# A change to a kernel

A Trainium2 kernel in Tile. Each change is traced through the code before it is run; then its result is given, and at the end why.

## The inputs

From the reference program:

~~~python
D_MODEL = 1024
BATCH = 1
SEQ = 512
DEPTH = 1
EPS = 1e-6
D_MIX = D_MODEL
HG_HEADS = 4
HG_DK = 128
HG_DV = 128
HG_WIDTH = HG_HEADS * HG_DV
HG_CHUNK = 64
NSA_HEADS = 8
NSA_KV_GROUPS = 2
NSA_HD = 64
NSA_WIDTH = NSA_HEADS * NSA_HD
NSA_KV = NSA_KV_GROUPS * NSA_HD
CMP_BLOCK = 32
CMP_STRIDE = 16
CMP_HIDDEN = 256
SEL_BLOCK = 64
N_SEL = 16
WINDOW = 512
Q_BLOCK = 128
ROPE_THETA = 10000.0
N_EXPERTS = 64
TOP_K = 8
N_GROUPS = 8
TOPK_GROUPS = 4
EXPERT_HIDDEN = 256
SHARED_HIDDEN = 256
ROUTED_SCALE = 2.5
EXPERT_BLOCK = 128
IN_SPLITS = (HG_WIDTH,) * 4 + (NSA_WIDTH,) + (NSA_KV,) * 6 + (3 * NSA_HEADS,)
IN_COLS = 4 * HG_WIDTH + NSA_WIDTH + 6 * NSA_KV + 3 * NSA_HEADS
DEPTH_2 = 2
HEAD_DIM = 64
N_Q_HEADS = 8
N_KV_HEADS = 2
ATTN_WIDTH = N_Q_HEADS * HEAD_DIM
KV_WIDTH = N_KV_HEADS * HEAD_DIM
LRU_HEADS = 4
LRU_WIDTH = LRU_HEADS * HEAD_DIM
CONV_GROUPS = 4
CONV_WIDTH = CONV_GROUPS * HEAD_DIM
MIX_WIDTH = ATTN_WIDTH + LRU_WIDTH + CONV_WIDTH
WINDOW_2 = 128
def setup_inputs(seed=0):
    out = dict(first_inputs(seed))
    for name, value in second_inputs(seed + 1).items():
        if name != "x":
            out[name + "_2"] = value
    return out
def setup_inputs(seed=0):
    import zlib
    import numpy as np
    out = dict(_drawn_inputs(seed))
    spreads = {}
    factors = {'norm1_g': 2.745,
     'hg_norm_g': 5.719,
     'cmp_pos_k': 8.0,
     'cmp_b1_k': 44.363,
     'cmp_b1_v': 43.662,
     'attn_sinks_2': 3.595,
     'lru_gate_a_b_2': 25.472,
     'lru_gate_x_b_2': 8.0,
     'g_final_2': 8.108,
     'cmp_pos_v': 6.705,
     'norm2_g': 3.924}
    for name, (base, spread) in spreads.items():
        noise = np.random.default_rng([zlib.crc32(name.encode()), seed]).standard_normal(out[name].shape)
        drawn = base * np.exp(spread * noise) if base else spread * noise
        out[name] = __import__('jax').numpy.asarray(drawn.astype(out[name].dtype))
    for name, factor in factors.items():
        out[name] = (out[name] * factor).astype(out[name].dtype)
    return out
~~~

## The kernel

This version passes the check below. Parts that the changes do not touch are left out, as marked.

~~~python
from contextlib import nullcontext
import numpy as np
import concourse.bass as bass
import concourse.tile as tile
from concourse import mybir
F32 = mybir.dt.float32
F32R = mybir.dt.float32r
BF = mybir.dt.bfloat16
I32 = mybir.dt.int32
U8 = mybir.dt.uint8
U32 = mybir.dt.uint32
AF = mybir.ActivationFunctionType
OP = mybir.AluOpType
AX = mybir.AxisListType
S = 512
D = 1024
KT = 8
EPS = 1e-6
NEG = -1e30
DNRAW = 3
MXB = 7
NE = 64
FIRST = 3
SLOTS = [128] * FIRST + ([128] * 3 + [120] + [112] + [108] + [104] + [100] * 2 + [96] * 2 + [92] * 2 + [88] * 4 + [84] * 3 +
         [80] * 6 + [76] * 4 + [72] * 3 + [68] * 5 + [64] * 2 + [60] * 4 + [56] * 4 + [52] * 3 + [48] * 2 +
         [44] * 2 + [40] * 3 + [36] * 2 + [28])
HEAVY = 14
_MID = list(range(FIRST + HEAVY, NE - 1))
RANK = (list(range(FIRST)) + [_MID[i // 2] if i % 2 == 0 else _MID[-1 - i // 2] for i in range(len(_MID))]
        + list(range(FIRST, FIRST + HEAVY)) + [NE - 1])
CAP = [SLOTS[r] for r in RANK]
def const_arrays():
    half = 32
    inv = (10000.0 ** (-np.arange(half, dtype=np.float64) / half)).astype(np.float32)
# ... lines 35 to 69 left out
    cpk = np.zeros((128, 270), np.float32)
    cpk[:, 206:270] = np.array(RANK)[None, :]
    cpk[:, 0:128] = np.arange(128)[None, :]
    g = np.arange(8)
    cpk[:, 128:192] = (g[None, :] < g[:, None]).astype(np.float32).reshape(1, 64)
# ... lines 75 to 78 left out
    cpk[:, 192:204] = ids.reshape(128, 12)
    cpk[:, 204] = 512.0 + np.arange(128)
    cpk[:, 205] = -cpk[:, 204]
    cst["cpk"] = cpk
    cst["cap"] = np.broadcast_to(np.array(CAP, np.float32)[None], (128, NE)).copy()
    e = np.arange(NE)
    key = (NE - 1 - e + np.where(e < FIRST, (FIRST - e) << 20, 0)).astype(np.float32)
    kc = np.zeros((NE, NE + 2), np.float32)
    kc[:, :NE] = key[None]
    kc[:, NE] = key
    kc[:, NE + 1] = e
# ... lines 90 to 92 left out
def vec_layout(inputs):
    cols, off = [], 0
    def add(name, a):
# ... lines 96 to 99 left out
        cols.append(a)
# ... lines 101 to 120 left out
class Kern:
# ... lines 122 to 126 left out
    def bank(self, tag):
        return self.ps.tile([128, 512], F32, name="ps_" + tag, tag=tag, bufs=self.banks[tag])
    def after(self, ins):
        return self.tc.issue_after(ins.ins) if ins is not None else nullcontext()
    def mm3(self, ps, ah, al, bh, bl, first, last):
        mm = self.nc.tensor.matmul
        mm(ps, ah, bh, start=first, stop=False)
        mm(ps, ah, bl, start=False, stop=False)
        return mm(ps, al, bh, start=False, stop=last)
    def split(self, src, hi, lo, eng=None):
        self.copied = self.nc.scalar.copy(hi, src)
        self.rest = self.nc.vector.tensor_tensor(lo, src, hi.bitcast(F32), OP.subtract)
    def raw(self):
        return self.wp.tile([128, 2048], F32, name="wraw", tag="wraw", bufs=3)
# ... lines 141 to 146 left out
    def mod_acc(self, src, cact, col0):
        nc = self.nc
        acc = self.m4.tile([128, 1024], F32, name="macc", tag="macc", bufs=3)
        for k in range(8):
            if self.mslots is not None and self.mcount % 6 < 4:
                w = self.mslots[:, self.mcount % 6]
            else:
                w = self.m4.tile([128, 1024], F32, name="mraw", tag="mraw", bufs=2)
            self.mcount += 1
            nc.gpsimd.dma_start(w, src[k * 128:(k + 1) * 128, col0:col0 + 1024])
# ... lines 157 to 165 left out
        ps = self.bank(tag)
# ... lines 167 to 174 left out
    def setup(self):
# ... lines 176 to 186 left out
        self.cpk = cp.tile([128, 334], F32, name="cpk")
# ... lines 188 to 191 left out
    def rstd_cols(self, ss, out, first=None):
        nc = self.nc
        with self.after(first):
            sq = nc.scalar.activation(out, ss, AF.Sqrt, bias=self.eps, scale=1.0 / D)
        nc.vector.reciprocal(out, out)
        return sq
    def phase_a(self):
        nc, p, bp = self.nc, self.p, self.bp
        self.w0 = self.load_w(p["w_in"][0], 512, 256)
        xt = self.ap_.tile([128, 4, D], F32, name="xt", tag="tok")
# ... lines 202 to 205 left out
        acc = self.ppl.tile([128, 2, D], F32, name="acc0", tag="pp")
        for n in range(2):
            for k in range(8):
# ... lines 209 to 211 left out
                w = w2[:, k % 2 * D:k % 2 * D + D]
                self.hold = nc.sync.dma_start(w, p["w_ada"][0, k * 128:(k + 1) * 128, (1 - n) * D:(2 - n) * D])
# ... lines 214 to 220 left out
        for i in range(4):
            nc.scalar.activation(junk[:, 0:D], xt[:, i], AF.Square, accum_out=ss[:, i:i + 1])
# ... lines 223 to 239 left out
        self.hh = self.hp.tile([128, KT, S], F32R, name="hh", tag="hh")
        self.hl = self.hp.tile([128, KT, S], F32R, name="hl", tag="hl")
        bs = self.bank("sc")
        self.ps0 = [self.bank("pj") for _ in range(2)]
        for k in range(KT):
# ... lines 245 to 248 left out
            nc.scalar.activation(self.hh[:, k], h, AF.Identity, bias=b)
            nc.vector.scalar_tensor_tensor(self.hl[:, k], h, b, self.hh[:, k].bitcast(F32), op0=OP.add,
                                           op1=OP.subtract)
        for k in range(KT):
            wh, wl = self.wk(self.w0, k)
            for a in range(2):
                c = slice(a * 128, (a + 1) * 128)
                self.mm3(self.ps0[a], wh[:, c], wl[:, c], self.hh[:, k], self.hl[:, k], k == 0, k == KT - 1)
    def load_w(self, src, c0, n):
        return self.split_w(self.load_raw(src, c0, n), n)
    def load_raw(self, src, c0, n, eng=None):
        w = self.raw()
        wv = w[:, :8 * n].rearrange("p (k c) -> p k c", k=8)
        (eng or self.nc.sync).dma_start(wv, src.rearrange("(k p) c -> p k c", p=128)[:, :, c0:c0 + n])
        return wv
    def split_w(self, wv, n):
        out = []
        for a in range(2):
            hi, lo = self.whl()
            hv = hi[:, :4 * n].rearrange("p (k c) -> p k c", k=4)
            lv = lo[:, :4 * n].rearrange("p (k c) -> p k c", k=4)
            self.split(wv[:, 4 * a:4 * a + 4], hv, lv)
            out.append((hv, lv))
# ... lines 272 to 275 left out
    def fm(self, w, c0, n=128):
        ps = self.bank(self.pj)
        for k in range(KT):
            h, l = self.wk(w, k)
            self.mm3(ps[0:n, :], h[:, c0:c0 + n], l[:, c0:c0 + n], self.hh[:, k], self.hl[:, k], k == 0, k == KT - 1)
        return ps
    def tm(self, w, c0, n, ps, i):
        for k in range(KT):
            h, l = self.wk(w, k)
            t = slice(i * 128, (i + 1) * 128)
            self.mm3(ps, self.hh[:, k, t], self.hl[:, k, t], h[:, c0:c0 + n], l[:, c0:c0 + n], k == 0, k == KT - 1)
# ... lines 287 to 302 left out
    def b_consts(self):
# ... lines 304 to 318 left out
        nc.sync.dma_start(self.cpk[:, 0:270], p["cpk"])
        nc.sync.dma_start(self.cpk[:, 270:334], p["router_bias"][0:1, :].to_broadcast([128, 64]))
# ... lines 321 to 324 left out
    def rope(self, dst, src):
        nc = self.nc
        ps = self.bank("pj")
        nc.tensor.matmul(ps, self.rot, src, start=True, stop=True)
        t1 = self.mid.tile([128, S], F32, name="rt", tag="rt", bufs=1)
        nc.vector.tensor_tensor(t1, src, self.cos, OP.mult)
        nc.vector.tensor_tensor(dst, ps, self.sin, OP.mult)
        nc.vector.tensor_tensor(dst, dst, t1, OP.add)
    def b_mods(self):
        yield from self.mod_sub(0, 0)
        cols, rows = [], []
        for n in (3, 4, 2, 5):
            for v in self.mod_acc(self.p["w_ada"][0], self.cact, n * D):
                if v is None:
                    yield
            if n in (3, 4):
                t = self.cp.tile([128, 8], F32, name=f"mc{n}")
                self.mod_cols(v, t, self.vec("b_ada", n * 8, 8), "sc")
                cols.append(t)
            else:
                self.row_bc(v, n * D, "sc")
                rows.append(v)
# ... lines 347 to 351 left out
    def kv_proj(self, win):
# ... lines 353 to 361 left out
        for b in range(2):
# ... lines 363 to 367 left out
            self.kr.append(k_)
# ... lines 369 to 371 left out
        for i2 in range(2):
            ps = self.bank("pj")
            for ii in range(2):
                self.tm(w, 0, 256, ps[:, ii * 256:(ii + 1) * 256], 2 * i2 + ii)
# ... lines 376 to 380 left out
        ps = self.fm(w, 0, 24)
# ... lines 382 to 384 left out
        ps = self.bank("tr")
# ... lines 386 to 389 left out
    def tok_proj(self, win, dst, c0, fn):
        for c in range(2):
            w = self.load_w(win, c0 + 256 * c, 256)
            for i2 in range(2):
                ps = self.bank("pj")
                for ii in range(2):
                    self.tm(w, 0, 256, ps[:, ii * 256:(ii + 1) * 256], 2 * i2 + ii)
# ... lines 397 to 399 left out
    def phase_b(self):
# ... lines 401 to 454 left out
        oh = [big.tile(F4, F32R, name="oh", tag="big") for _ in range(2)]
# ... lines 456 to 468 left out
        self.hh = self.hp.tile([128, KT, S], F32R, name="h2h", tag="hh")
# ... lines 470 to 479 left out
        for h in range(2):
            for c in range(4):
                w = self.load_w(p["w_out"][0], 256 * c, 256)
                cs = slice(256 * c, 256 * (c + 1))
# ... lines 484 to 510 left out
            for k in range(0, KT, 2):
# ... lines 512 to 517 left out
                for kk in range(2):
# ... lines 519 to 525 left out
                    self.split(t, self.hh[:, k + kk, hs], self.hl[:, k + kk, hs])
                pb = self.bank("pj" if h else "sc")
                for ii in range(2):
                    for kk in range(2):
                        c0 = (2 * ii + kk) * 128
                        nc.tensor.transpose(pb[:, c0:c0 + 128], t2[:, kk * 256 + ii * 128:kk * 256 + ii * 128 + 128],
                                            self.ident)
                nc.scalar.copy(h2[:, :, k * 128:(k + 2) * 128], pb[:].rearrange("p (i c) -> p i c", i=2))
            if h:
# ... lines 535 to 537 left out
                self.lgT = self.m4.tile([128, S], F32, name="lgT", tag="mraw", bufs=2)[0:64]
                nc.scalar.copy(self.lgT, psr[0:64, :])
            for ii in range(2):
                i = 2 * h + ii
                nc.gpsimd.dma_start(self.h2d[i * 128:(i + 1) * 128, :], h2[:, ii])
        self.dump("x1", self.x1[:])
    def compress(self, win):
# ... lines 545 to 548 left out
        for n, nm in enumerate("kv"):
# ... lines 550 to 552 left out
            R = self.m4.tile([128, 16, 2, 32], F32, name="R", tag="macc", bufs=3)
            for g in range(2):
# ... lines 555 to 557 left out
                src = T2.rearrange("p (c j two) -> p j c two", j=8, two=2)
                pe = self.vec("pe_" + nm, 0, 16)
                nc.vector.tensor_tensor(R[:, 0:8, g, 0:31], src[:, :, 0:31, 0],
                                        pe[:, 0:8, None].to_broadcast([128, 8, 31]), OP.add)
                nc.vector.tensor_tensor(R[:, 8:16, g, 0:31], src[:, :, 1:32, 0],
# ... lines 563 to 608 left out
    def hg_inputs(self, win):
# ... lines 610 to 623 left out
        with self.after(self.hold):
# ... lines 625 to 631 left out
    def hg_levels(self):
# ... lines 633 to 639 left out
        def diag_level(li):
            for h in range(4):
                ps = self.bank("tr")
                for i in range(4):
                    t_ = slice(i * 128, (i + 1) * 128)
# ... lines 645 to 652 left out
        for li in range(1, 10):
# ... lines 654 to 679 left out
            for h in range(4):
                th = tv[:, h * hb:(h + 1) * hb]
                qv = QP[:, h].rearrange("p (n two m) -> p n two m", two=2, m=m)
                kv = KS[:, h].rearrange("p (n two m) -> p n two m", two=2, m=m)
                if m == 1:
                    nc.vector.tensor_tensor(qv[:, :, 1, 0], qv[:, :, 1, 0], th[:, :, 0], OP.mult)
                    nc.vector.tensor_tensor(kv[:, :, 0, 0], kv[:, :, 0, 0], th[:, :, 1], OP.mult)
                else:
                    nc.vector.tensor_tensor(qv[:, :, 1], qv[:, :, 1], th[:, :, 0:1].to_broadcast([128, hb, m]), OP.mult)
                    nc.vector.tensor_tensor(kv[:, :, 0], kv[:, :, 0], th[:, :, 1:2].to_broadcast([128, hb, m]), OP.mult)
# ... lines 690 to 727 left out
    def nsa_cmp(self, i, qn):
        nc, mid, bp = self.nc, self.mid, self.bp
        t_ = slice(i * 128, (i + 1) * 128)
# ... lines 731 to 757 left out
    def nsa_att(self, i, g, pct, qr):
        nc, mid, bp = self.nc, self.mid, self.bp
        t_ = slice(i * 128, (i + 1) * 128)
        nk = (i + 1) * 128
        gp = slice(g * 64, (g + 1) * 64)
# ... lines 763 to 797 left out
    def row_bc(self, acc, col0, tag):
        nc = self.nc
        b = self.m4.tile([128, D], F32, name="brow", tag="mraw", bufs=2)
        nc.gpsimd.dma_start(b, self.p["b_ada"][0:1, col0:col0 + 1024].to_broadcast([128, 1024]))
        for a in range(2):
            cs = slice(a * 512, (a + 1) * 512)
            ps = self.bank(tag)
            nc.tensor.matmul(ps, self.ones, acc[:, cs], start=True, stop=True)
            nc.vector.tensor_tensor(acc[:, cs], ps, b[:, cs], OP.add)
    def load_gu(self, gu, n=0, first=None):
        nc = self.nc
        if len(gu.shape) == 3:
            gv = gu.rearrange("o k c -> (o k) c").rearrange("(p k) c -> p k c", p=128)
        else:
            gv = gu.rearrange("(k p) c -> p k c", p=128)
        if n % 4 == 0:
            pieces = []
            for a in range(2):
                w = self.raw() if a or first is None else first
                nc.sync.dma_start(w[:].rearrange("p (k c) -> p k c", k=4), gv[:, 4 * a:4 * a + 4])
                pieces += [w[:, 0:1024], w[:, 1024:2048]]
            return pieces
        tag = ("hh", "hl", "tok")[n % 4 - 1]
        w = (self.ap_ if tag == "tok" else self.hp).tile([128, 4096], F32, name="wbig", tag=tag)
        for a in range(2):
            nc.sync.dma_start(w[:, a * 2048:(a + 1) * 2048].rearrange("p (k c) -> p k c", k=4), gv[:, 4 * a:4 * a + 4])
        return [w[:, b * 1024:(b + 1) * 1024] for b in range(4)]
    def load_dn(self, dn, n=0):
        if len(dn.shape) == 3:
            dv = dn.rearrange("o k c -> (o k) c").rearrange("(p k) c -> p k c", p=128)
        else:
            dv = dn.rearrange("(k p) c -> p k c", p=128)
        w = self.raw() if n % 4 == 0 else self.cpool.tile([128, 2048], F32, name="dnraw", tag="dnraw", bufs=DNRAW)
        self.loaded = self.nc.sync.dma_start(w[:].rearrange("p (k c) -> p k c", k=2), dv)
        return w
    def gu_piece(self, raws, n):
        hi, lo = self.whl()
        self.split(raws[n], hi, lo)
        v = "p (k c) -> p k c"
        return hi[:].rearrange(v, k=2), lo[:].rearrange(v, k=2)
    def dn_piece(self, raws, half):
        hi, lo = self.whl()
        v = "p (k c) -> p k c"
        hv, lv = hi[:].rearrange(v, k=2), lo[:].rearrange(v, k=2)
        src = raws[:].rearrange(v, k=2)[:, :, half * 512:(half + 1) * 512]
        nc = self.nc
        with self.after(self.mark3):
            nc.scalar.copy(hv, src)
        nc.vector.tensor_tensor(lv, src, hv.bitcast(F32), OP.subtract)
        return hv, lv
    def expert_act(self, ps, scale, m, split=None):
        nc, c = self.nc, self.cpool
        s = c.tile([128, 256], F32, name="es", tag="es", bufs=2)[0:m]
        self.silu = nc.scalar.activation(s, ps[0:m, 0:256], AF.Silu)
        a = c.tile([128, 256], F32, name="ea", tag="ea", bufs=2)[0:m]
        self.last = nc.vector.scalar_tensor_tensor(a, s, scale[0:m], ps[0:m, 256:512], op0=OP.mult, op1=OP.mult)
        pst = self.bank("at")
        with self.after(self.mark2):
            for k in range(2):
                nc.tensor.transpose(pst[:, k * 128:k * 128 + m], a[:, k:256:2], self.ident[0:m, 0:m])
        src = pst[:, 0:256].rearrange("p (k t) -> p k t", k=2)[:, :, 0:m]
        if not split:
            af = c.tile([128, 2, 128], F32, name="eaf", tag="eaf", bufs=2)
            self.turned = self.turned[1:] + [nc.scalar.copy(af[:, :, 0:m], src)]
            return af, None, None
        ah = c.tile([128, 2, 128], F32R, name="eah", tag="eaf", bufs=2)
        al = c.tile([128, 2, 128], F32R, name="eal", tag=split)
        self.split(src, ah[:, :, 0:m], al[:, :, 0:m])
        self.turned = self.turned[1:] + [self.copied]
        return None, ah, al
    def shared_up(self, h, banks, tbank, tmp, first=None):
        nc = self.nc
        pss = [self.bank(t) for t in banks]
        for n in range(4):
            with self.tc.issue_after(first) if first is not None and n == 3 else nullcontext():
                gh, gl = self.gu_piece(self.shg, n)
            for ii in range(2):
                t = slice((2 * h + ii) * 128, (2 * h + ii + 1) * 128)
                for j in range(2):
                    k = 2 * n + j
                    self.mm3(pss[ii], self.hh[:, k, t], self.hl[:, k, t], gh[:, j], gl[:, j], k == 0, k == KT - 1)
        ahl = self.m4.tile([128, 2, 2, 2, 128], F32R, name="sha", tag="mraw", bufs=2)
        for ii in range(2):
            s, a = tmp[ii][:, 0:256], tmp[ii][:, 256:512]
            nc.scalar.activation(s, pss[ii][:, 0:256], AF.Silu)
            nc.vector.tensor_tensor(a, s, pss[ii][:, 256:512], OP.mult)
            pst = self.bank(tbank)
            for k in range(2):
                nc.tensor.transpose(pst[:, k * 128:(k + 1) * 128], a[:, k * 128:(k + 1) * 128], self.ident)
            self.split(pst[:, 0:256].rearrange("p (k t) -> p k t", k=2), ahl[:, 0, ii], ahl[:, 1, ii])
        return ahl
    def shared_down(self):
        nc, c = self.nc, self.cpool
        for i in range(4):
            nc.gpsimd.dma_start(self.accd[0][i * 128:(i + 1) * 128, :], self.x1[:, i])
        ys = [self.m4.tile([128, D], F32, name="sy", tag="macc", bufs=3) if i % 2 else
              c.tile([128, D], F32, name="sy", tag="ey", bufs=2) for i in range(4)]
        for half in range(2):
            cs = slice(half * 512, (half + 1) * 512)
            dh, dl = self.dn_piece(self.shd, half)
            for i in range(4):
                ahl = self.sha[i // 2]
                ps = self.bank("dn")
                for k in range(2):
                    self.mm3(ps, ahl[:, 0, i % 2, k], ahl[:, 1, i % 2, k], dh[:, k], dl[:, k], k == 0, k == 1)
                nc.vector.tensor_tensor(ys[i][:, cs], ps, self.g2[:, cs], OP.mult)
                if half:
                    nc.gpsimd.dma_start(self.accd[1][i * 128:(i + 1) * 128, :], ys[i])
    def phase_c(self):
        nc, p, c = self.nc, self.p, self.cpool
        hh, hl = self.hh, self.hl
        accd = [self.dp.tile([S, D], F32, name=f"acc{n}d") for n in range(2)]
        self.mark = self.mark2 = self.mark3 = None
        self.onesb = c.tile([128, 128], BF, name="onesb")
        self.tri = c.tile([128, 128], BF, name="tri")
        self.iob = c.tile([128, 128], BF, name="iob")
        iof, glow, bias = self.cpk[:, 0:128], self.cpk[:, 128:192].rearrange("p (a b) -> p a b", a=8), self.cpk[:, 270:334]
        self.ids = self.cpk[:, 192:204].rearrange("p (i n) -> p i n", i=4)
        self.dmy = self.cpk[:, 204:206]
        nc.vector.memset(self.onesb, 1.0)
        nc.vector.tensor_scalar(self.tri, iof, self.ids[:, 0, 0:1], None, op0=OP.is_gt)
        nc.vector.tensor_copy(self.iob, iof)
        key = c.tile([NE, NE + 2], F32, name="key")
        nc.sync.dma_start(key, p["key"])
        self.cap = c.tile([128, NE], F32, name="cap")
        nc.sync.dma_start(self.cap, p["cap"])
        self.accd = accd
        self.ring = []
        for n in range(4):
            r = c.tile([128, D], F32, name=f"ring{n}", tag="ring", bufs=4)
            nc.vector.memset(r, 0.0)
            self.ring.append(r)
        psl = self.bank("tr")
        for i in range(4):
            nc.tensor.transpose(psl[:, i * 64:(i + 1) * 64], self.lgT[:, i * 128:(i + 1) * 128], self.ident[0:64, 0:64])
        E4 = [128, 4, 64]
        def t4(name, dt=F32):
            return c.tile(E4, dt, name=name, tag=name)
        def f(t_):
            return t_[:].rearrange("p i e -> p (i e)")
        sco = t4("sco")
        sig = nc.scalar.activation(f(sco), psl[:, 0:256], AF.Sigmoid)
        cho = t4("cho")
        nc.vector.tensor_tensor(cho, sco, bias[:, None, :].to_broadcast(E4), OP.add)
        t8 = c.tile([128, 32, 8], F32, name="t8", tag="es", bufs=2)
        for n in range(32):
            nc.vector.max(t8[:, n], f(cho)[:, n * 8:(n + 1) * 8])
# ... lines 945 to 951 left out
        nc.vector.tensor_tensor(ce, other, own, OP.is_equal)
# ... lines 953 to 958 left out
        nc.vector.tensor_scalar(pen, gm, 1e30, -1e30, op0=OP.mult, op1=OP.add)
        mk = t4("mk")
        v8 = "p i (g e) -> p (i g) e"
        gmf = gm[:].rearrange("p i g -> p (i g)")[:, :, None].to_broadcast([128, 32, 8])
        penf = pen[:].rearrange("p i g -> p (i g)")[:, :, None].to_broadcast([128, 32, 8])
        nc.vector.tensor_tensor(mk[:].rearrange(v8, g=8), cho[:].rearrange(v8, g=8), gmf, OP.mult)
        nc.vector.tensor_tensor(mk[:].rearrange(v8, g=8), mk[:].rearrange(v8, g=8), penf, OP.add)
        m8 = c.tile([128, 4, 8], F32, name="m8")
        sel = t4("sel")
        for i in range(4):
            nc.vector.max(m8[:, i], mk[:, i])
            nc.vector.match_replace(sel[:, i], m8[:, i], mk[:, i], -3e38)
        nc.vector.tensor_scalar(f(sel), f(sel), -3e38, None, op0=OP.is_equal)
        selb = t4("selb", BF)
        nc.vector.tensor_copy(f(selb), f(sel))
        wt = t4("wt")
        nc.vector.tensor_tensor(f(wt), f(sco), f(sel), OP.mult)
        den = c.tile([128, 4], F32, name="den")
        nc.vector.tensor_reduce(den, wt, AX.X, OP.add)
        nc.vector.reciprocal(den, den)
        for i in range(4):
            nc.vector.tensor_scalar(wt[:, i], wt[:, i], den[:, i:i + 1], 2.5, op0=OP.mult, op1=OP.mult)
        self.widx = c.tile([128, NE], F32, name="widx")
        self.iidx = c.tile([128, NE], I32, name="iidx")
        pos0, RH0 = self.positions(sel, selb, FIRST), self.columns(wt, cho, FIRST)
# ... lines 984 to 986 left out
        self.sha.append(self.shared_up(1, ("gu", "gu"), "gu", [c.tile([128, 512], F32, name="ssa", tag="th", bufs=2)
# ... lines 988 to 991 left out
        for j in range(4):
            nc.tensor.matmul(cps[0:NE, 0:64], self.onesb[:, 0:NE], selb[:, j], start=j == 0, stop=j == 3)
        cpc = self.bank("at")
        for j in range(4):
            nc.tensor.matmul(cpc[0:NE, 0:1], selb[:, j], self.onesb[:, 0:1], start=j == 0, stop=j == 3)
        ccol = c.tile([NE, 2], F32, name="ccol")
        nc.vector.tensor_copy(ccol[:, 0:1], cpc[0:NE, 0:1])
        nc.vector.scalar_tensor_tensor(ccol[:, 1:2], ccol[:, 0:1], 64.0, key[:, NE:NE + 1], op0=OP.mult, op1=OP.add)
        rank = c.tile([NE, NE + 1], F32, name="rank")
        nc.vector.scalar_tensor_tensor(rank[:, 0:NE], cps[0:NE, 0:64], 64.0, key[:, 0:NE], op0=OP.mult, op1=OP.add)
        nc.vector.tensor_scalar(rank[:, 0:NE], rank[:, 0:NE], ccol[:, 1:2], None, op0=OP.is_gt)
        nc.vector.tensor_reduce(rank[:, NE:NE + 1], rank[:, 0:NE], AX.X, OP.add)
        perm = c.tile([NE, NE], F32, name="perm")
        nc.vector.tensor_scalar(perm, self.cpk[0:NE, 206:270], rank[:, NE:NE + 1], None, op0=OP.is_equal)
        for src in (sel, wt):
            pst = self.bank("tr")
            for i in range(4):
                nc.tensor.transpose(pst[0:NE, i * 128:(i + 1) * 128], src[:, i], self.ident)
            sT = c.tile([NE, S], F32, name="sT", tag="tl", bufs=2)
            nc.scalar.copy(sT, pst[0:NE, :])
            pso = self.bank("dn")
            for i in range(4):
                nc.tensor.matmul(pso[:, i * 64:(i + 1) * 64], sT[:, i * 128:(i + 1) * 128], perm, start=True, stop=True)
            nc.vector.tensor_copy(f(src), pso[:, 0:256])
        nc.vector.tensor_copy(f(selb), f(sel))
        self.pos, self.RH = self.positions(sel, selb, NE), self.columns(wt, cho, NE)
# ... lines 1018 to 1020 left out
        nc.tensor.matmul(cpp[0:1, 0:64], key[:, NE + 1:NE + 2], perm, start=True, stop=True)
        nc.tensor.matmul(cpp[0:1, 64:128], ccol[:, 0:1], perm, start=True, stop=True)
        self.order = c.tile([1, NE], I32, name="order")
# ... lines 1024 to 1031 left out
        for n in range(NE):
            if n % 2 == 0 and n + 6 < NE:
                with self.after(self.last):
                    self.slots(n + 6, 2, self.pos, self.RH)
            e = slice(n, n + 1) if n < FIRST else bass.ds(self.order_at(self.order[0:1, n:n + 1]), 1)
            gu = self.load_gu(p["w_exp_gu"][0, e], n)
            dns.append(self.load_dn(p["w_exp_dn"][0, e], n))
            pg = self.routed_up(self.ring[n % 4], gu, CAP[n])
            if n + 4 < NE:
                self.gather(n + 4)
            if pend is not None:
                self.routed_down(*pend[1], dns[n - 1], self.iidx[:, n - 1:n], CAP[n - 1], n - 1)
            pend = e, self.expert_act(pg, self.widx[:, n:n + 1], CAP[n], {NE - 2: "sco", NE - 1: "mk"}.get(n))
        self.routed_down(*pend[1], dns[NE - 1], self.iidx[:, NE - 1:NE], CAP[NE - 1], NE - 1)
        self.fin = self.raw()[:, 0:D]
        with self.after(self.loaded):
            nc.sync.dma_start(self.fin, p["final_g"][None, :].to_broadcast([128, D]))
        self.pre = []
        for c0, ins in zip((0, 2816), self.turned):
            with self.after(ins):
                self.pre.append(self.load_raw(p["w_ffn1_gu_2"][0], c0, 256, nc.scalar))
        self.mark = self.mark2 = self.mark3 = None
        self.overflow()
    def order_at(self, ap):
        return self.nc.values_load(ap, [mybir.EngineType.SP], min_val=0, max_val=NE - 1,
                                   skip_runtime_bounds_check_because="the order is a permutation of the experts")
    def gather(self, n):
        self.gather_rows(self.ring[n % 4], self.iidx[:, n:n + 1], CAP[n])
    def gather_rows(self, g, i_ap, cap):
        self.nc.gpsimd.indirect_dma_start(out=g[0:cap], out_offset=None, in_=self.h2d[:],
                                          in_offset=bass.IndirectOffsetOnAxis(ap=i_ap[0:cap], axis=0),
                                          bounds_check=S - 1, oob_is_err=False)
    def positions(self, sel, selb, n):
        nc, c = self.nc, self.cpool
        ps = self.bank("sl")
# ... lines 1067 to 1071 left out
        nc.vector.scalar_tensor_tensor(pos, ps[:, 0:4 * n].rearrange("p (i e) -> p i e", i=4), 1.0, sel[:, :, 0:n],
# ... lines 1073 to 1075 left out
    def columns(self, wt, tmp, n):
        nc, c = self.nc, self.cpool
        RH = c.tile([128, 4, n, 6], BF, name=f"RH{n}")
        w, r = wt[:, :, 0:n], tmp[:, :, 0:n]
# ... lines 1080 to 1087 left out
    def slots(self, e0, n, pos, RH):
        ps = self.bank("sl")
        for e in range(e0, e0 + n):
            self.slot_sums(ps[:, (e - e0) * 6:(e - e0) * 6 + 6], pos[:, :, e], RH[:, :, e])
        self.slot_lists(ps, n, self.widx[:, e0:e0 + n], self.iidx[:, e0:e0 + n])
    def slot_sums(self, ps, pos, rh):
        nc = self.nc
        for i in range(4):
            oh = self.cpool.tile([128, 128], BF, name="oh1", tag="oh1", bufs=4)
            nc.vector.tensor_scalar(oh, self.iob, pos[:, i:i + 1], None, op0=OP.is_equal)
            nc.tensor.matmul(ps, oh, rh[:, i], start=i == 0, stop=i == 3)
    def slot_lists(self, ps, n, widx, iidx):
        nc, c = self.nc, self.cpool
# ... lines 1101 to 1109 left out
        nc.vector.tensor_tensor(iidx, t[:, :, 2], u, OP.add)
    def overflow(self):
        nc, c, p, tc = self.nc, self.cpool, self.p, self.tc
        most = nc.values_load(self.cnt[0:1, 64:65], min_val=0, max_val=S)
        with tc.If(most > 0):
            with tc.For_i(0, NE, 1) as n:
                n_e = nc.values_load(self.cnt[0:1, bass.ds(n, 1)], min_val=0, max_val=S)
                with tc.If(n_e > 0):
# ... lines 1118 to 1122 left out
                    cap = c.tile([128, 1], F32, name="ovc", tag="ovc")
                    nc.vector.tensor_copy(cap, self.cap[:, bass.ds(n, 1)])
                    nc.vector.tensor_scalar(pos, pos, cap, None, op0=OP.subtract)
                    for r in range(-(-(S - min(CAP)) // 128)):
                        if r:
                            nc.vector.tensor_scalar(pos, pos, -128.0, None, op0=OP.add)
                        ps = self.bank("sl")
                        self.slot_sums(ps[:, 0:6], pos, rh)
                        wi = c.tile([128, 1], F32, name="ovw", tag="ovw")
                        ii = c.tile([128, 1], I32, name="ovi", tag="ovi")
                        self.slot_lists(ps, 1, wi, ii)
                        self.mark = self.mark2 = self.mark3 = None
                        gu, dn = self.load_gu(p["w_exp_gu"][0, e], 1), self.load_dn(p["w_exp_dn"][0, e], 1)
                        g = self.ring[0]
                        self.gather_rows(g, ii, 128)
                        self.routed_down(*self.expert_act(self.routed_up(g, gu, 128), wi, 128), dn, ii, 128, r)
    def routed_up(self, g, gu, m):
        nc, c = self.nc, self.cpool
        th = c.tile([128, KT, 128], F32R, name="th", tag="th", bufs=2)
        tl = c.tile([128, KT, 128], F32R, name="tl", tag="tl", bufs=2)
        for a in range(2):
            ps = self.bank("tr")
            for k in range(4):
                with self.after(self.mark):
                    nc.tensor.transpose(ps[:, k * 128:k * 128 + m], g[0:m, 4 * a + k:D:8], self.ident[0:m, 0:m])
            pv = ps[:].rearrange("p (k t) -> p k t", k=4)[:, :, 0:m]
            self.split(pv, th[:, 4 * a:4 * a + 4, 0:m], tl[:, 4 * a:4 * a + 4, 0:m])
        pg = self.bank("gu")
        for n in range(4):
            gh, gl = self.gu_piece(gu, n)
            self.mark3 = self.copied
            for j in range(2):
                k = 2 * n + j
                mm = self.mm3(pg[0:m], th[:, k, 0:m], tl[:, k, 0:m], gh[:, j], gl[:, j], k == 0, k == KT - 1)
                if k == 2:
                    self.mark = mm
        return pg
    def routed_down(self, af, ah, al, dn, i_ap, m, n):
        nc, c = self.nc, self.cpool
        if af is not None and n % 2:
            y = self.m4.tile([128, D], F32, name="ey", tag="macc", bufs=3)
        else:
            y = c.tile([128, D], F32, name="ey", tag="ey" if af is not None else "th", bufs=2)
        dv = dn[:].rearrange("p (k c) -> p k c", k=2)
        for half in range(2):
            cs = slice(half * 512, (half + 1) * 512)
            ps = self.bank("dn")
            if af is None:
                dh, dl = self.dn_piece(dn, half)
                for k in range(2):
                    self.mark2 = self.mm3(ps[0:m], ah[:, k, 0:m], al[:, k, 0:m], dh[:, k], dl[:, k], k == 0, k == 1)
            else:
                for k in range(2):
                    self.mark2 = nc.tensor.matmul(ps[0:m], af[:, k, 0:m], dv[:, k, cs], start=k == 0, stop=k == 1)
            nc.vector.tensor_tensor(y[0:m, cs], ps[0:m], self.g2[0:m, cs], OP.mult)
        nc.gpsimd.indirect_dma_start(out=self.accd[n % 2][:], in_=y[0:m], in_offset=None, compute_op=OP.add,
                                     out_offset=bass.IndirectOffsetOnAxis(ap=i_ap[0:m], axis=0),
                                     bounds_check=S - 1, oob_is_err=False)
    def moe_end(self, A, B):
        nc, p, d = self.nc, self.p, self.dpool
        area, fg = self.ap_.tile([128, 4, D], F32, name="fin", tag="tok"), self.fin
        ys = [self.m4.tile([128, D], F32, name="mo", tag=t, bufs=b) for t, b in (("macc", 3),) * 2 + (("mraw", 2),) * 2]
        self.xT = d.tile([128, KT, S], F32, name="xT")
        zs = self.hp.tile([128, 4, D], F32, name="mo2", tag="hh")
        for i in range(4):
            for dst, src in ((ys[i], self.accd[0]), (zs[:, i], self.accd[1])):
                nc.sync.dma_start(dst, src[i * 128:(i + 1) * 128, :])
        hh = self.hp.tile([128, KT, S], F32R, name="dhh", tag="hh")
        hl = self.hp.tile([128, KT, S], F32R, name="dhl", tag="hl")
        w = d.tile([128, 1], F32, name="sqw", tag="sqw", bufs=1)
        seq = [nc.scalar.sqrt(w, self.eps)]
        st = [d.tile([128, 6], F32, name="ss3", tag="ss3", bufs=2) for _ in range(2)]
        def sums(n):
            y, z, i, ss = ys[n], area[:, n], n % 2, st[n // 2]
            junk = hl[:, 2 * n:2 * n + 2].rearrange("p k s -> p (k s)")
            nc.vector.tensor_tensor(y, y, zs[:, n], OP.add)
            with self.after(seq[-1]):
                seq.append(nc.scalar.activation(junk, y, AF.Square, accum_out=ss[:, i:i + 1]))
            nc.vector.tensor_tensor(z, y, fg, OP.mult)
            with self.after(seq[-1]):
                seq.append(nc.scalar.activation(y, z, AF.Square, accum_out=ss[:, 2 + i:3 + i]))
        def turned(h):
            for k in range(0, KT, 2):
                ps = self.bank("fm" if h == 0 else "dn")
                for kk in range(2):
                    for i in range(2):
                        c0 = (2 * kk + i) * 128
                        nc.tensor.transpose(ps[:, c0:c0 + 128], area[:, 2 * h + i, (k + kk) * 128:(k + kk + 1) * 128],
                                            self.ident)
                with self.after(seq[-1] if h == 0 else None):
                    cp = nc.scalar.copy(self.xT[:, k:k + 2, h * 256:(h + 1) * 256], ps[:].rearrange("p (k s) -> p k s", k=2))
            if h == 0:
                seq.append(cp)
        def first(h):
            r, q, rq = (st[h][:, 2 * j:2 * j + 2] for j in range(3))
            seq.append(self.rstd_cols(r, r, seq[-1]))
            nc.vector.tensor_tensor(rq, r, r, OP.mult)
            nc.vector.tensor_tensor(q, q, rq, OP.mult)
        def second(h):
            r, q, rq = (st[h][:, 2 * j:2 * j + 2] for j in range(3))
            seq.append(self.rstd_cols(q, q, seq[-1]))
# ... lines 1224 to 1233 left out
        with self.tc.high_priority():
# ... lines 1235 to 1242 left out
            self.norm_half(0, A, B, b0[:, 0:256], hh, hl)
            with self.after(self.bcast):
                turned(1)
            b1 = second(1)
            self.norm_half(1, A, B, b1[:, 0:256], hh, hl)
        for h, ps in enumerate((b0, b1)):
            t = self.th("sq", "sq", 3)
            nc.scalar.copy(t, ps[:, 256:512])
            x = self.xT[:, :, h * 256:(h + 1) * 256]
            for k in range(0, KT, 4):
                with self.after(self.hold):
                    nc.vector.tensor_tensor(x[:, k:k + 4], x[:, k:k + 4], t[:, None, :].to_broadcast([128, 4, 256]), OP.mult)
        self.dump("x2", self.xT[:])
        self.hh, self.hl = hh, hl
        self.first = 3
    def mod_sub(self, l, s):
        nc, cp = self.nc, self.cp
        src = self.p["w_mod_2"][l]
        res = []
        for n in range(3):
            col0 = (3 * s + n) * D
            acc = None
            for v in self.mod_acc(src, self.cact2, col0):
# ... lines 1266 to 1270 left out
            res.append(t)
# ... lines 1272 to 1281 left out
    def tick(self):
        if self.mg is not None:
            try:
                with self.after(self.hold):
# ... lines 1286 to 1290 left out
    def th(self, name, tag, n):
# ... lines 1292 to 1294 left out
    def sq_add(self, k, h):
        nc = self.nc
        x = self.xT[:, k, h * 256:(h + 1) * 256]
        t = self.th("sq", "sq", 3)
# ... lines 1299 to 1305 left out
        else:
            self.ssp.append(self.bank("sm"))
# ... lines 1308 to 1315 left out
        ps = self.bank("sm")
# ... lines 1317 to 1320 left out
    def norm_h(self, A, B):
        nc = self.nc
        hh = self.hp.tile([128, KT, S], F32R, name="dhh", tag="hh")
        hl = self.hp.tile([128, KT, S], F32R, name="dhl", tag="hl")
        for h in range(2):
            if h:
                self.rs.append(self.rstd_bank(1))
            self.norm_half(h, A, B, self.rs[h], hh, hl)
        self.hh, self.hl = hh, hl
        self.first = 3
    def norm_half(self, h, A, B, rs, hh, hl):
        nc, hs = self.nc, slice(h * 256, (h + 1) * 256)
        for k in range(KT):
            t = self.th("hn", "hn", 3)
            a, b = A[:, k:k + 1], B[:, k:k + 1]
            nc.vector.scalar_tensor_tensor(t, self.xT[:, k, hs], a, rs, op0=OP.mult, op1=OP.mult)
            nc.scalar.activation(hh[:, k, hs], t, AF.Identity, bias=b)
            self.hold = nc.vector.scalar_tensor_tensor(hl[:, k, hs], t, b, hh[:, k, hs].bitcast(F32), op0=OP.add,
                                                       op1=OP.subtract)
    def fmh(self, w, c0):
# ... lines 1341 to 1343 left out
        ps = self.bank("fm")
        for h in range(2):
            hs = slice(h * 256, (h + 1) * 256)
            for k in range(KT):
                wh, wl = self.wk(w, k)
                self.mm3(ps[:, hs], wh[:, c0:c0 + 128], wl[:, c0:c0 + 128], self.hh[:, k, hs], self.hl[:, k, hs],
                         k == 0, k == KT - 1)
        return ps
    def ffn(self, gu, dn, G, late):
# ... lines 1353 to 1355 left out
        for gi, nf in enumerate((8, 8, 6)):
            n = 0
            for pr in range(nf // 2):
# ... lines 1359 to 1362 left out
                else:
                    wg = self.load_w(gu, c0, 256)
                    wu = self.load_w(gu, 2816 + c0, 256)
                for j in range(2):
# ... lines 1367 to 1371 left out
                    self.split(s, ah[:, n], al[:, n])
# ... lines 1373 to 1377 left out
            self.down(dn, f0, list(range(nf)), G, gi == 2)
            f0 += nf
    def down(self, dn, f0, order, G, last):
# ... lines 1381 to 1384 left out
        for h in range(2 if last else 1):
            N = 256 if last else S
            hs = slice(h * 256, h * 256 + N)
            for dp in range(4):
                w = self.raw()
                wv = w[:, :nf * 256].rearrange("p (k c) -> p k c", k=nf)
                nc.sync.dma_start(wv, dn[f0 * 128:(f0 + nf) * 128].rearrange("(k p) c -> p k c", p=128)[:, :, dp * 256:(dp + 1) * 256])
                ps = [self.bank("dn")[:, 0:N], self.bank("dn")[:, 0:N]]
                for b in range(2):
                    k0, k1 = 4 * b, min(4 * b + 4, nf)
                    hi, lo = self.whl()
                    n = k1 - k0
                    hv = hi[:, :n * 256].rearrange("p (k c) -> p k c", k=n)
                    lv = lo[:, :n * 256].rearrange("p (k c) -> p k c", k=n)
                    self.split(wv[:, k0:k1], hv, lv)
                    for j in range(2):
                        cs = slice(j * 128, (j + 1) * 128)
                        for n in range(k0, k1):
                            k = order[n]
                            self.mm3(ps[j], hv[:, k - k0, cs], lv[:, k - k0, cs], ah[:, k, hs], al[:, k, hs],
# ... lines 1405 to 1440 left out
    def mixer(self, l, G):
# ... lines 1442 to 1447 left out
        kk = self.m4.tile([128, 1024], F32, name="kk", tag="mraw", bufs=2)[:, 0:S]
        swab = self.m4.tile([128, 1024], F32, name="swab", tag="mraw", bufs=2)[:].bitcast(BF).rearrange(
# ... lines 1450 to 1471 left out
        for ps in proj2(768):
# ... lines 1473 to 1475 left out
            lxps.append(t)
        for ps in proj2(1024):
            t = mx("gl")
            nc.scalar.activation(t[:, 0:S], ps, AF.Gelu_apprx_tanh)
            gls.append(t)
        lru = []
        for c in range(2):
# ... lines 1483 to 1491 left out
            lru.append((lc, na, ig))
        w = self.load_w(win, 512, 256)
        ps = self.fmh(w, 0)
        nc.scalar.copy(kk, ps)
        for c in range(2):
            lc, na, ig = lru[c]
            for n, (dst, bn) in enumerate(((na, "ga_b"), (ig, "gx_b"))):
                ps = self.bank("fm")
                nc.tensor.matmul(ps, gw[n, c], lc, start=True, stop=True)
                nc.scalar.activation(dst, ps, AF.Sigmoid, bias=self.vec(bn, l * 2 + c))
        vf = self.t2("vf")
        nc.scalar.copy(vf, self.fm(w, 128))
        ps = self.bank("sm")
# ... lines 1505 to 1517 left out
        for c in range(2):
# ... lines 1519 to 1532 left out
            self.split(gl, ah[:, 4 + c], al[:, 4 + c])
# ... lines 1534 to 1536 left out
        for ps in proj2(1536):
# ... lines 1538 to 1540 left out
            scps.append(t)
        for c, ps in enumerate(proj2(1792)):
            nc.vector.tensor_tensor(scps[c][:, 2:514], scps[c][:, 2:514], ps, OP.mult)
        for c, ps in enumerate(proj2(1280)):
# ... lines 1545 to 1550 left out
            self.split(sc, ah[:, 6 + c], al[:, 6 + c])
        self.down(p["w_out_2"][l], 0, [0, 1, 2, 3, 6, 7, 4, 5], G, True)
    def swa(self, l, i, q, kk, v, swab):
        nc, d = self.nc, self.dpool
        t_ = slice(i * 128, (i + 1) * 128)
# ... lines 1556 to 1559 left out
        pp = [self.m4.tile([128, 4, 256], F32, name="swp", tag="macc", bufs=3) for _ in range(2)]
        for h in range(0, 8, 2):
            ps = self.bank("dn")[:, 0:2 * nk].rearrange("p (t k) -> p t k", t=2)
            g = h // 4
            gp = slice(g * 64, (g + 1) * 64)
# ... lines 1565 to 1600 left out
    def phase_d(self):
# ... lines 1602 to 1626 left out
        for h in range(2):
            rs = self.rstd_bank(h) if h else self.rs[0]
            ys = []
# ... lines 1630 to 1646 left out
def body(tc, p, dbg=None, stop=None):
    K = Kern(tc, p, dbg, stop)
    PS = bass.MemoryType.PSUM
    with tc.tile_pool(name="cst", bufs=1) as K.cp, \
            tc.tile_pool(name="wts", bufs=3) as K.wp, \
            tc.tile_pool(name="hT", bufs=1) as K.hp, \
            tc.tile_pool(name="tok", bufs=1) as K.ap_, \
            tc.tile_pool(name="m4", bufs=2) as K.m4, \
# ... lines 1655 to 1670 left out
        with tc.tile_pool(name="psc", bufs=1, space=PS, reuse_waits="tile") as K.ps, \
                tc.tile_pool(name="cpool", bufs=1, reuse_waits="tile") as K.cpool:
# ... lines 1673 to 1700 left out
~~~

## The check

Each version is built for the chip and then run in the instruction-level simulator with its race detector on. The run must end, and the outputs must be finite and agree with the reference within bounds. A version can fail by a data race, a semaphore race, a deadlock, NaN or inf, wrong values, a read of memory that it has not written, or a refusal by the build. The simulator fills memory that was never written with NaN and refuses most reads of bytes that still belong to an earlier tile. Tile gives a tile its slot at its first write; tiles of one tag take their slots in the order in which the code first writes them, while other ready work may be reordered; a deadlock over slots is found when the kernel is built.

## Change 1, to the kernel above

~~~diff
--- before.py
+++ after.py
@@ -19,6 +19,7 @@
 NEG = -1e30
 DNRAW = 3
 MXB = 7
+KEEP = 3
 NE = 64
 FIRST = 3
 SLOTS = [128] * FIRST + ([128] * 3 + [120] + [112] + [108] + [104] + [100] * 2 + [96] * 2 + [92] * 2 + [88] * 4 + [84] * 3 +
@@ -922,7 +923,7 @@
         self.cap = c.tile([128, NE], F32, name="cap")
         nc.sync.dma_start(self.cap, p["cap"])
         self.accd = accd
-        self.ring = []
+        self.ring, self.kept = [], []
         for n in range(4):
             r = c.tile([128, D], F32, name=f"ring{n}", tag="ring", bufs=4)
             nc.vector.memset(r, 0.0)
@@ -1051,7 +1052,9 @@
             with self.after(ins):
                 self.pre.append(self.load_raw(p["w_ffn1_gu_2"][0], c0, 256, nc.scalar))
         self.mark = self.mark2 = self.mark3 = None
+        self.load_sums()
         self.overflow()
+        self.add_kept()
     def order_at(self, ap):
         return self.nc.values_load(ap, [mybir.EngineType.SP], min_val=0, max_val=NE - 1,
                                    skip_runtime_bounds_check_because="the order is a permutation of the experts")
@@ -1132,10 +1135,11 @@
                         ii = c.tile([128, 1], I32, name="ovi", tag="ovi")
                         self.slot_lists(ps, 1, wi, ii)
                         self.mark = self.mark2 = self.mark3 = None
-                        gu, dn = self.load_gu(p["w_exp_gu"][0, e], 1), self.load_dn(p["w_exp_dn"][0, e], 1)
+                        gu, dn = self.load_gu(p["w_exp_gu"][0, e], 2), self.load_dn(p["w_exp_dn"][0, e], 1)
                         g = self.ring[0]
                         self.gather_rows(g, ii, 128)
-                        self.routed_down(*self.expert_act(self.routed_up(g, gu, 128), wi, 128), dn, ii, 128, r)
+                        self.routed_down(*self.expert_act(self.routed_up(g, gu, 128), wi, 128), dn, ii, 128, 0)
+            self.load_sums(True)
     def routed_up(self, g, gu, m):
         nc, c = self.nc, self.cpool
         th = c.tile([128, KT, 128], F32R, name="th", tag="th", bufs=2)
@@ -1175,18 +1179,56 @@
                 for k in range(2):
                     self.mark2 = nc.tensor.matmul(ps[0:m], af[:, k, 0:m], dv[:, k, cs], start=k == 0, stop=k == 1)
             nc.vector.tensor_tensor(y[0:m, cs], ps[0:m], self.g2[0:m, cs], OP.mult)
+        if n >= NE - KEEP:
+            if n == NE - 1:
+                hi, lo = (c.tile([128, D], F32R, name="kept", tag=t, bufs=2) for t in ("th", "tl"))
+            else:
+                k2 = c.tile([128, 2048], F32R, name="kept", tag="dnraw", bufs=DNRAW)
+                hi, lo = k2[:, 0:D], k2[:, D:2 * D]
+            self.split(y[0:m], hi[0:m], lo[0:m])
+            self.kept.append((hi, lo))
+            return
         nc.gpsimd.indirect_dma_start(out=self.accd[n % 2][:], in_=y[0:m], in_offset=None, compute_op=OP.add,
                                      out_offset=bass.IndirectOffsetOnAxis(ap=i_ap[0:m], axis=0),
                                      bounds_check=S - 1, oob_is_err=False)
+    def load_sums(self, again=False):
+        nc = self.nc
+        if not again:
+            self.ys = [self.m4.tile([128, D], F32, name="mo", tag=t, bufs=b)
+                       for t, b in (("mraw", 2),) * 2 + (("macc", 3),) * 2]
+            self.zs = self.hp.tile([128, 4, D], F32, name="mo2", tag="hh")
+        for dst, n, i in ((self.ys[0], 0, 0), (self.zs[:, 0], 1, 0), (self.ys[1], 0, 1), (self.zs[:, 1], 1, 1),
+                          (self.zs[:, 2], 1, 2), (self.zs[:, 3], 1, 3), (self.ys[2], 0, 2), (self.ys[3], 0, 3)):
+            nc.sync.dma_start(dst, self.accd[n][i * 128:(i + 1) * 128, :])
+    def add_kept(self):
+        nc, c = self.nc, self.cpool
+        e0 = NE - KEEP
+        idf = c.tile([128, KEEP], F32, name="idf")
+        nc.vector.tensor_copy(idf, self.iidx[:, e0:NE])
+        oz = c.tile([128, 2, 128], F32R, name="oz", tag="wt")
+        for i in range(4):
+            oh = c.tile([128, 2, 128], F32R, name="oz2", tag=("cho", "sel")[i % 2])
+            ohs = [oh[:, 0], oh[:, 1], oz[:, i % 2]]
+            for n in range(KEEP):
+                m = CAP[e0 + n]
+                nc.vector.tensor_scalar(ohs[n][0:m], self.cpk[0:m, 0:128], 128.0 * i, idf[0:m, n:n + 1], op0=OP.add,
+                                        op1=OP.is_equal)
+            y = self.ys[i]
+            nc.vector.tensor_tensor(y, y, self.zs[:, i], OP.add)
+            for half in range(2):
+                cs = slice(half * 512, (half + 1) * 512)
+                ps = self.bank(("dn", "gu")[i % 2])
+                for n in range(KEEP):
+                    m = CAP[e0 + n]
+                    for w in range(2):
+                        nc.tensor.matmul(ps, ohs[n][0:m], self.kept[n][w][0:m, cs], start=n + w == 0,
+                                         stop=n == KEEP - 1 and w == 1)
+                nc.vector.tensor_tensor(y[:, cs], y[:, cs], ps, OP.add)
     def moe_end(self, A, B):
         nc, p, d = self.nc, self.p, self.dpool
         area, fg = self.ap_.tile([128, 4, D], F32, name="fin", tag="tok"), self.fin
-        ys = [self.m4.tile([128, D], F32, name="mo", tag=t, bufs=b) for t, b in (("macc", 3),) * 2 + (("mraw", 2),) * 2]
+        ys = self.ys
         self.xT = d.tile([128, KT, S], F32, name="xT")
-        zs = self.hp.tile([128, 4, D], F32, name="mo2", tag="hh")
-        for i in range(4):
-            for dst, src in ((ys[i], self.accd[0]), (zs[:, i], self.accd[1])):
-                nc.sync.dma_start(dst, src[i * 128:(i + 1) * 128, :])
         hh = self.hp.tile([128, KT, S], F32R, name="dhh", tag="hh")
         hl = self.hp.tile([128, KT, S], F32R, name="dhl", tag="hl")
         w = d.tile([128, 1], F32, name="sqw", tag="sqw", bufs=1)
@@ -1195,7 +1237,6 @@
         def sums(n):
             y, z, i, ss = ys[n], area[:, n], n % 2, st[n // 2]
             junk = hl[:, 2 * n:2 * n + 2].rearrange("p k s -> p (k s)")
-            nc.vector.tensor_tensor(y, y, zs[:, n], OP.add)
             with self.after(seq[-1]):
                 seq.append(nc.scalar.activation(junk, y, AF.Square, accum_out=ss[:, i:i + 1]))
             nc.vector.tensor_tensor(z, y, fg, OP.mult)
~~~

### Trace

1. Hunks in order.
 - `KEEP = 3`: a constant.
 - `self.kept = []`.
 - `load_sums()` goes before `overflow()`, and `add_kept()` after it.
 - `overflow`: `load_gu(..., 2)` moves the tag from hh to hl; `routed_down(..., 0)` fixes the y tag and accd index; `load_sums(True)` sits under the outer `If`, after the `For_i`.
 - `routed_down`: for n >= 61, y is split into tiles of tags dnraw, th and tl, and no scatter is issued.
 - `load_sums`: ys in mraw and macc, zs in hh, eight DMAs on sync.
 - `add_kept`: idf, one-hots in tags wt, cho and sel, banks dn and gu.
 - `moe_end`: takes `self.ys`; the loads and the zs add are removed.

2. Which experts are kept, and how wide are they? `RANK` puts ranks 3..16 at positions 49..62 and rank 63 last, so positions 61 and 62 are ranks 15 and 16. In SLOTS, index 14-15 is 92, 16-19 is 88, and the last is 28. Hence CAP is 92, 88, 28. `routed_down` gets n = 61, 62, 63 in that order, so `self.kept[n]` matches `CAP[e0 + n]`. Every access to kept uses `[0:m]` with the same m, so no unwritten row is read.

3. The dnraw tag has 3 buffers. `load_dn` uses it for n % 4 != 0. First writes run dn57, dn58, dn59, dn61, dn62, kept61 (iteration 62, after `load_dn(62)`), dn63, kept62. Slots: dn57 a, dn58 b, dn59 c, dn61 a, dn62 b, kept61 c, dn63 a, kept62 b. Could dn63 wait for something that waits for it? It needs dn61 released, whose last readers are the matmuls of `routed_down(61)` in iteration 62, and it follows kept61, which needs only y61. kept62 needs dn62 released; `dn_piece(62)` reads dn62 before y62 exists. No cycle.

4. The th tag has 2 buffers. Experts 62 and 63 have `split` set, so af is None and their y also takes th. Order: th62 s0, th63 s1, y62 s0, y63 s1, kept63 hi s0. y62's last reader is now the subtract of its split, ahead of kept63 in the code. tl: tl62, tl63, then kept63 lo in tl62's slot. Sizes: [128, 8, 128] and [128, 1024] at 4 bytes are both 4096 per partition; the dnraw kept tile is [128, 2048], as is dnraw.

5. Does overflow starve on slots held until `add_kept`? kept61 and kept62 leave one dnraw slot, and kept63 leaves one th and one tl. The loop holds one of each per round, with 484/128 rounded up to 4 rounds. Each round's th, tl and dn are last read by matmuls of that same round, before the next round's first write. Slots come from the free ones, so the single slot is reused each round. With n = 0 and af set, y takes "ey" and not macc. gu with n = 2 takes hl, last held by expert 62. zs holds hh, and nothing in the loop asks for hh any more. raw is full (fin and two pre), but n % 4 is 2 for gu and 1 for dn, so raw is not asked for either.

6. Can ys get their slots before overflow? Two come from mraw, whose two sha tiles are finished once `shared_down` ends. Two come from macc, which has 3. `self.g2` may live in macc, since `rows.append(v)` keeps mod_acc tiles; the lines assigning it are left out. If so, g2 plus two ys make 3 of 3, and overflow's y is in ey. The macc y of expert 61 is freed by its split. Room suffices either way.

7. Are the accd reads ordered after the scatters? accd are tiles of a DRAM pool, so Tile adds the dependence from each accumulating scatter to the sync DMA; two DMAs have no order of their own, as the Trainium skill's DMA page states, only a completion wait. That wait comes from tracked access to `self.accd[n]`. The last scatters are n = 60 and 59 outside overflow. Overflow's scatters all go to accd[0], same-tile writes that are serialised.

8. If overflow runs, is its contribution lost or doubled? `load_sums(True)` rereads whole rows of accd after the loop, overwriting ys and zs before `y += zs`. accd never holds the kept base slots, so they are added exactly once. Overflow rows of experts 61..63 are scattered with n = 0, which is below 61, so they are not kept by mistake.

9. Are the one-hots right? `cpk[:, 0:128]` is 0..127; adding 128*i and comparing with idf gives 1 where the slot's token is in block i. Dummy ids appear to start at 512 (`512.0 + np.arange(128)`), and the largest compared value is 511, so an empty slot adds nothing. Its y row is finite: ring was memset to 0 and only takes real rows. idf copies iidx[:, 61:64], and `slots(62, 2)` runs at n = 56, so all three columns exist. Both integers are far under 2^24, so fp32 equality is exact.

10. Matmul legality: lhsT is [m, 128], rhs [m, 512], output [128, 512] fp32, exactly one bank. Both operands are F32R, written as F32R by VectorE or ScalarE. `start` holds only at n = 0, w = 0, and `stop` only at n = 2, w = 1; six matmuls form one group per bank. No second group opens in that bank meanwhile, as each `self.bank` tile holds its own bank. VectorE then reads one PSUM and one SBUF input, which is allowed.

11. Reuse of the one-hot tiles: tags wt, cho and sel have one buffer of 1024 bytes, and oz and oh are also 2*128*4 = 1024. The last printed readers of wt, cho and sel are `positions` and `columns` before the expert loop. i = 2 takes cho again after i = 0's matmuls; oz[:, 0] is rewritten at i = 2 behind a tracked read. The tags of pos and RH's other temporaries are partly left out; RH has its own name, and no printed line aliases these.

12. Removed in `moe_end`: the accd loads and the zs add. `y + zs` now happens in `add_kept`, ahead of `sums`; dhh takes hh once zs is released there. m4 and hp outlive cpool, so ys survive. Space grows by idf only, 12 bytes before padding.

13. `split` inside `routed_down` rewrites `self.copied`. mark3 reads it straight after `gu_piece`, and turned straight after the split in `expert_act`; neither sees the new value.

14. No fault was found. The riskiest access is holding dnraw, th and tl slots across overflow; `routed_down(..., 0)` and `load_gu(..., 2)` close it together with one free slot per tag. A remaining risk is what the omitted lines hold in the reused tags. The forecast is a pass.

Verdict before the run: it passes the check (chance of passing: 82 in 100).

### Result

The version deadlocked.

~~~text
DeadlockException: Deadlock detected!
Tile oz2_11792 (needed by I-11793, InstTensorScalarPtr from kernel.py::1214) is waiting for a slot of tag 'cho' of pool 'cpool' (bufs=1); all of that tag's slots are held by oz2_11750.
Tile oz2_11813 (needed by I-11814, InstTensorScalarPtr from kernel.py::1214) is waiting for a slot of tag 'sel' of pool 'cpool' (bufs=1); all of that tag's slots are held by oz2_11771.
Tile mraw_12472 (needed by I-12473, InstDMACopy from kernel.py::157) is waiting for a slot of tag 'mraw' (without tag= or offset=, a tile's tag is its name) of pool 'm4' (bufs=2); all of that tag's slots are held by mo_11235, mo_11236.
Tile wraw_12207 (needed by I-12208, InstDMACopy from kernel.py::263) is waiting for a slot of tag 'wraw' (without tag= or offset=, a tile's tag is its name) of pool 'wts' (bufs=3); all of that tag's slots are held by wraw_11229, wraw_11231, wraw_11233.
Tile dnraw_11326 (needed by I-11262, BassTileConditionalBlock from kernel.py::1117) is waiting for a slot of tag 'dnraw' (without tag= or offset=, a tile's tag is its name) of pool 'cpool' (bufs=3); only 2 of that tag's slots are held (by kept_11082, kept_11186), but this control-flow block can't start until as many are free as its body uses.
If the tiles on a line above must be live at the same time, raise bufs= for their tag or give some of them another tag.
  line 1738, in kernel: with tile.TileContext(nc, schedule_with_timeline_sim=True) as tc:
~~~

## Trying a fix

The `dnraw` line says that the conditional block I-11262 cannot start: kept_11082 and kept_11186 hold two of three slots, and the one left is fewer than its body uses. The `cho`, `sel`, `mraw` and `wraw` lines name other tiles waiting; none is the block's. Step 5 reused one slot per round, but the block asks for its body's slots beforehand: (512 - 28)/128 gives four rounds, each with new `dnraw`, `th` and `tl` tiles. The kept tiles live until `add_kept`, after the block. The `tag="dnraw"` line set it off; `tag=t` for `th` and `tl` repeats the slip with one of two slots. A repair needs homes the body never asks for: `ring` slots of experts 61 and 62, and `tok` after expert 63's weights.

~~~diff
--- before.py
+++ after.py
@@ -1181,9 +1181,11 @@
             nc.vector.tensor_tensor(y[0:m, cs], ps[0:m], self.g2[0:m, cs], OP.mult)
         if n >= NE - KEEP:
-            if n == NE - 1:
-                hi, lo = (c.tile([128, D], F32R, name="kept", tag=t, bufs=2) for t in ("th", "tl"))
+            if n == NE - KEEP:
+                hi, lo = (c.tile([128, D], F32R, name="kept", tag="ring", bufs=4) for _ in range(2))
             else:
-                k2 = c.tile([128, 2048], F32R, name="kept", tag="dnraw", bufs=DNRAW)
-                hi, lo = k2[:, 0:D], k2[:, D:2 * D]
+                if n == NE - KEEP + 1:
+                    self.kt = self.ap_.tile([128, 4 * D], F32R, name="kept", tag="tok")
+                o = (n - NE + KEEP - 1) * 2 * D
+                hi, lo = self.kt[:, o:o + D], self.kt[:, o + D:o + 2 * D]
             self.split(y[0:m], hi[0:m], lo[0:m])
             self.kept.append((hi, lo))
~~~

The printed body allocates neither `ring` nor `tok`, so all `dnraw`, `th` and `tl` slots can be free when the block starts. Expert 61's split follows the last reads of rings 1 and 2; the `tok` tile is first written after `routed_up` of expert 63, and `area` takes the tag after `add_kept`. Sizes match, 4096 and 16384 bytes per partition. Left-out uses of these tags, or a second wait hidden by the first, remain the risk; a pass is likelier than not. Chance of passing: 77 in 100.

The patched version passed the check.

The run confirms that the block starts once the kept tiles leave `dnraw`, `th` and `tl`; the patched version was not run on a chip. The patch cures the fault for the check and keeps the whole change. The message names only `dnraw` for the block, and moving only those tiles was not run, so it is not proven that `th` and `tl` repeat the slip. Nor are homes that the body never asks for the only repair: the message also offers more `bufs=` for the tag, which was not tried. It adds a wait: `area` shares `tok` with kept tiles, so `sums` cannot write it until `add_kept` has read them.

## Why change 1 failed

The deciding rule comes from the message: a control-flow block "can't start until as many are free as its body uses". The slots are counted at the block's start, not round by round.

The release cannot come first. The kept tiles are released after the matmuls of `add_kept`, and the `y` sums that free each `ps` bank need `load_sums(True)` from inside the outer `If`. `add_kept` asks for eight bank tiles, and PSUM has eight banks, of which the tags `tr`, `sl` and `at` take some, so its later matmuls must wait for those sums.

Before the change no tile of these tags stayed live across `overflow()`: `routed_down` scattered each y to `accd`, and its `dn`, `th` and `tl` were finished with before the block.

On a chip. The build stops while the instructions are being ordered, so no program exists and nothing reaches a chip.

On a chip. The build stops while the instructions are being ordered, so no program exists and nothing reaches a chip.

The trace in hindsight. Step 5 asked the right question and closed it wrongly: "Slots come from the free ones, so the single slot is reused each round." It treated the rounds as straight-line code, although a Tile `If` is scheduled as a discrete unit. The two `tc.If` lines, the two kept tiles against `DNRAW = 3` and the four rounds were all in view, and the step counted the last two itself.

Step 14 repeated the claim, "one free slot per tag", and its forecast of a pass was wrong. Step 5 assumed the same of `th` and `tl`; whether the block would be refused over those alone was not run, since the patched version moved all the kept tiles at once. Step 3's slot order agrees with the two holders in the message, but "No cycle" holds only up to the block. Steps 2, 4 and 9 recount correctly. No second fault showed.

To carry over. When a change keeps a tile live across a Tile `If` or loop whose body makes new tiles of the same tag, count the free slots at the block's start against the slots that the new tiles of the whole unrolled body use, not against one round. That need cannot exceed the tag's `bufs`: the patched version's body makes the same four `dnraw` tiles with `DNRAW = 3`, and it passes.
